# A change to a kernel

A Trainium2 kernel in raw Bass. Each change is traced through the code before it is run; then its result is given, and at the end why.

## The inputs

From the reference program:

~~~python
D_MODEL = 2048
BATCH = 1
SEQ = 256
DEPTH = 1
DEC_BATCH = 1
DEC_SEQ = 1024
PAST_LEN = 512
GRID_W = 64
NA_HEADS = 16
HEAD_DIM = 64
NA_WIDTH = NA_HEADS * HEAD_DIM
POOL_WINDOWS = (2, 4, 8, 16)
N_POOL = len(POOL_WINDOWS)
POOL_WIDTH = D_MODEL // 2
POOL_GROUP = POOL_WIDTH // N_POOL
MIX_WIDTH = NA_WIDTH + POOL_WIDTH
IN_WIDTH = 3 * NA_WIDTH + POOL_WIDTH
NA_MAX_ROWS = 8
NA_COLS = 16
Q_BLOCK_ROWS_MAX = 8
Q_BLOCK_COLS = 16
CTX_Q_BLOCK = 128
N_EXPERTS = 16
EC_CAPACITY_FACTOR = 2
D_EXPERT = 1024
N_MOD = 6
RMS_EPS = 1e-6
NEG_INF = -1e30
kernel_name = "hybrid_na_pool_ec_diffusion_step"
_drawn_inputs = setup_inputs
def setup_inputs(seed: int = 0) -> dict:
    key = jax.random.key(seed)
    ks = jax.random.split(key, 20)
    nrm = lambda k, shape, s: jax.random.normal(k, shape, jnp.float32) * s
    return {
        'x_prompt': nrm(ks[0], (BATCH, SEQ, D_MODEL), 1.0),
        'x_sample': nrm(ks[1], (DEC_BATCH, DEC_SEQ, D_MODEL), 1.0),
        'cache_k': nrm(ks[2], (DEC_BATCH, DEPTH, PAST_LEN, NA_HEADS, HEAD_DIM), 1.0),
        'cache_v': nrm(ks[3], (DEC_BATCH, DEPTH, PAST_LEN, NA_HEADS, HEAD_DIM), 1.0),
        'c': nrm(ks[4], (DEC_BATCH, D_MODEL), 1.0),
        'c_ctx': nrm(ks[5], (D_MODEL,), 1.0),
        'w_mod': nrm(ks[6], (DEPTH, D_MODEL, N_MOD * D_MODEL), D_MODEL ** -0.5),
        'b_mod': nrm(ks[7], (DEPTH, N_MOD * D_MODEL), 0.02),
        'norm_mix': 1.0 + nrm(ks[8], (DEPTH, D_MODEL), 0.02),
        'norm_ffn': 1.0 + nrm(ks[9], (DEPTH, D_MODEL), 0.02),
        'w_in': nrm(ks[10], (DEPTH, D_MODEL, IN_WIDTH), D_MODEL ** -0.5),
        'rpb': nrm(ks[11], (DEPTH, NA_HEADS, 2 * NA_MAX_ROWS - 1, 2 * NA_COLS - 1), 0.1),
        'w_pool': nrm(ks[12], (DEPTH, N_POOL, POOL_GROUP, POOL_GROUP), POOL_GROUP ** -0.5),
        'pool_scale': 1.0 + nrm(ks[13], (DEPTH, POOL_WIDTH), 0.1),
        'w_out': nrm(ks[14], (DEPTH, MIX_WIDTH, D_MODEL), MIX_WIDTH ** -0.5),
        'w_router': nrm(ks[15], (DEPTH, D_MODEL, N_EXPERTS), D_MODEL ** -0.5),
        'w_gate': nrm(ks[16], (DEPTH, N_EXPERTS, D_MODEL, D_EXPERT), D_MODEL ** -0.5),
        'w_up': nrm(ks[17], (DEPTH, N_EXPERTS, D_MODEL, D_EXPERT), D_MODEL ** -0.5),
        'w_down': nrm(ks[18], (DEPTH, N_EXPERTS, D_EXPERT, D_MODEL), D_EXPERT ** -0.5),
        'norm_final': 1.0 + nrm(ks[19], (D_MODEL,), 0.02),
    }
def setup_inputs(seed=0):
    import zlib
    import numpy as np
    out = dict(_drawn_inputs(seed))
    spreads = {}
    factors = {'norm_mix': 2.837,
     'rpb': 8.0,
     'norm_final': 8.427,
     'cache_k': 8.0,
     'cache_v': 8.0,
     'norm_ffn': 4.887}
    for name, (base, spread) in spreads.items():
        noise = np.random.default_rng([zlib.crc32(name.encode()), seed]).standard_normal(out[name].shape)
        drawn = base * np.exp(spread * noise) if base else spread * noise
        out[name] = __import__('jax').numpy.asarray(drawn.astype(out[name].dtype))
    for name, factor in factors.items():
        out[name] = (out[name] * factor).astype(out[name].dtype)
    return out
~~~

## The kernel

This version passes the check below. Parts that the changes do not touch are left out, as marked.

~~~python
from contextlib import ExitStack
import numpy as np
import concourse.bass as bass
from concourse import mybir
ACT = mybir.ActivationFunctionType
ALU = mybir.AluOpType
AX = mybir.AxisListType
F32 = mybir.dt.float32
F32R = mybir.dt.float32r
U32 = mybir.dt.uint32
ds = bass.ds
P = 128
D = 2048
KD = D // P
LAT, CTX = 1024, 256
TOK = LAT + CTX
PAST = 512
H, DH = 16, 64
# ... lines 19 to 25 left out
NKL = KR * KC
NKEY = NKL + PAST
E = 16
FE = 1024
KF = FE // P
CAP_L, CAP_C = 2 * LAT // E, 2 * CTX // E
CAP = CAP_L + CAP_C
# ... lines 33 to 36 left out
TPG = GT // P
CH = 4096
CW = CH // KD
AHEAD = 1
# ... lines 41 to 44 left out
def block_diffusion_step(nc, xcat, condT, bmodT, normmT, normfT, nfin, poolsT, w_mod, w_in, wpool,
# ... lines 46 to 50 left out
    mean_d = nc.dram_tensor("window_mean_less_u", [D - NA_W, TOK], F32, kind="Internal").ap()
    y_d = nc.dram_tensor("y_resid", [TOK, D], F32, kind="Internal").ap()
    xn_d = nc.dram_tensor("x_ffn_normed", [TOK, D], F32, kind="Internal").ap()
    with ExitStack() as top:
        def sem(name):
            return top.enter_context(nc.semaphore(name))
        def sb(name, shape, dt=F32):
            return top.enter_context(nc.sbuf_tensor(name, shape, dt))
        ps = top.enter_context(nc.psum_tensor("ps", [P, 8, 512], F32))
# ... lines 60 to 66 left out
        mulT = sb("mulT", [P, 2, KD])
        addT = sb("addT", [P, 2, KD])
# ... lines 69 to 72 left out
        with ExitStack() as route:
            top_route = route
            idxL = route.enter_context(nc.sbuf_tensor("idxL", [P, E + 1], U32))
            idxC = route.enter_context(nc.sbuf_tensor("idxC", [P, E + 1], U32))
            gL = route.enter_context(nc.sbuf_tensor("gL", [P, E], F32))
            gC = route.enter_context(nc.sbuf_tensor("gC", [P, E], F32))
            router(nc, sem, locals())
            experts(nc, sem, locals())
        final_norm(nc, sem, locals())
def w_chunk(w, col, width=CW):
    return w[:, ds(col, width)].rearrange("(k p) n -> p k n", p=P)
# ... lines 84 to 90 stand in the diff
    chunk_used = sem("m_chunk_used")
    row_made = sem("m_row_made")
    row_turned = sem("m_row_turned")
    mod_read = sem("m_mod_read")
    with nc.sbuf_tensor("m_raw", [P, 2, CH], F32) as raw, nc.sbuf_tensor("m_row", [2, 2, CW], F32) as row, \
            nc.Block() as block:
        @block.sync
        def _(sp):
# ... lines 99 to 101 left out
            for s in range(2):
                sp.dma_start(raw[:, s, :].rearrange("p (k n) -> p k n", k=KD),
                             w_chunk(v["w_mod"], s * CW)).then_inc(chunk_in[s], 16)
            with sp.Fori(1, NCH // 2) as i:
                for s in range(2):
                    sp.wait_ge(chunk_used, i * 2 + s - 1)
                    sp.dma_start(raw[:, s, :].rearrange("p (k n) -> p k n", k=KD),
                                 w_chunk(v["w_mod"], i * 2 * CW + s * CW)).then_inc(chunk_in[s], 16)
# ... lines 110 to 114 left out
        def _(pe):
            pe.wait_ge(cond_ready, 1)
            with pe.Fori(0, NCH // 2) as i:
                for s in range(2):
                    pe.wait_ge(chunk_in[s], i * 16 + 16)
                    pe.wait_ge(mod_read, i * 2 + s + 1)
                    for k in range(KD):
                        last = nc.tensor.matmul(ps[0:2, s, 0:CW], cT[:, k, :], raw[:, s, k * CW:k * CW + CW],
# ... lines 123 to 125 left out
                    for b in range(CW // P):
# ... lines 127 to 130 left out
        def _(dve):
            dve.wait_ge(consts_in, 80)
            nc.vector.memset(v["ones"][:], 1.0)
            nc.vector.memset(mulT[:], 0.0).then_inc(mod_read, 2)
            with dve.Fori(0, NCH // 2) as i:
                for s in range(2):
                    dve.wait_ge(chunk_used, i * 2 + s + 1)
                    nc.vector.tensor_copy(row[:, s, :], ps[0:2, s, 0:CW]).then_inc(row_made, 1)
                    dve.wait_ge(row_turned, i * 2 + s + 1)
                    nc.vector.tensor_tensor(modT[:, ds(i * 4 + s * 2, 2), :],
                                            ps[:, 2 + s, 0:4].rearrange("p (b c) -> p b c", c=2),
                                            bmod[:, ds(i * 4 + s * 2, 2), :], ALU.add).then_inc(mod_read, 1)
            dve.wait_ge(mod_read, NCH + 2)
            for c in range(2):
                nc.vector.tensor_copy(addT[:, c, :], modT[:, 0:KD, c])
                nc.vector.scalar_tensor_tensor(out=mulT[:, c, :], in0=modT[:, KD:2 * KD, c], scalar=1.0,
                                               in1=nmT[:], op0=ALU.add, op1=ALU.mult)
def input_projection(nc, sem, v):
    ps, ident, modT, bmod, cT, mulT, addT = (v[n] for n in ("ps", "ident", "modT", "bmod", "cT", "mulT", "addT"))
    xcat, projT, w_in, w_mod, ones = v["xcat"], v["projT"], v["w_in"], v["w_mod"], v["ones"]
    NCH = IN_W // CW
# ... lines 152 to 172 left out
    with ExitStack() as ctx:
        def sb(name, shape, dt=F32):
            return ctx.enter_context(nc.sbuf_tensor(name, shape, dt))
# ... lines 176 to 183 left out
        tmp = sb("p_tmp", [P, 2, 512])
        acc = sb("p_acc", [P, 2, CW])
        stat = sb("p_stat", [P, 2, 2])
        block = ctx.enter_context(nc.Block())
        def piece(t, s, q):
            b, half = divmod(q, 2)
            return t[:, s, :].rearrange("p (k n) -> p k n", k=KD)[:, half * 8:half * 8 + 8, b * P:b * P + P]
# ... lines 191 to 193 left out
        def _(sp):
            def load_w(g, n, s):
                sp.wait_ge(w_lo_made, g * (NCH * NP) + n * NP + NP)
                sp.dma_start(slot(raw, s), w_chunk(w_in, n * CW)).then_inc(w_loaded[s], 16)
            def load_mod(g, n):
                sp.wait_ge(mod_step, g * (2 * KD * NCH) + n * (2 * KD) + AHEAD)
                sp.dma_start(modraw[:].rearrange("p (k n) -> p k n", k=KD),
                             w_chunk(w_mod, g * (NCH * CW) + n * CW + MB0 * P)).then_inc(mod_in, 16)
            for s in (mod_step, mod_turned):
                sp.sem_inc(s, AHEAD)
            with sp.Fori(0, 2) as g:
                sp.wait_ge(mod_step, g * (2 * KD * NCH) + AHEAD)
                for t in range(TPG):
                    if t >= 2:
                        sp.wait_ge(x_turned, g * (4 * TPG) + 4 * (t - 1))
                    sp.dma_start(xt[:, t % 2, :], xcat[ds(g * GT + t * P, P), :]).then_inc(x_in[t % 2], 16)
# ... lines 210 to 259 left out
        def _(dve):
            for n, (what, credit) in enumerate(((piece_used, SLOTS), (w_lo_made, SLOTS), (sums_read, 4),
                                                (mod_read, 1))):
                nc.vector.memset(tmp[:, 0, 64 * n:64 * n + 64], 0.0).then_inc(what, credit)
            dve.wait_ge(mod_read, 1)
            def scale_tile(g, t):
                st = stat[:, t % 2, :]
                at = g * (3 * TPG) + 3 * t
                dve.wait_ge(x_square, g * TPG + t + 1)
                nc.vector.tensor_scalar(st[:, 0:1], st[:, 0:1], 1.0 / D, EPS, ALU.mult, ALU.add).then_inc(x_rms, 1)
                dve.wait_ge(x_rms, at + 2)
                nc.vector.reciprocal(st[:, 0:1], st[:, 1:2]).then_inc(x_rms, 1)
                dve.wait_ge(x_rms, at + 3)
                nc.vector.tensor_scalar(xt[:, t % 2, :], xt[:, t % 2, :], st[:, 0:1], None, ALU.mult
                                        ).then_inc(x_scaled, 1)
            def modulate_tile(g, t):
                c = g if t >= 3 else 0
                def multiply_add(b):
# ... lines 278 to 282 left out
                    t3 = tmp[:, b % 2, :].rearrange("p (k n) -> p k n", k=4)
# ... lines 284 to 286 left out
                    nc.vector.tensor_tensor(t3, t3, a, ALU.add).then_inc(h_step, 1)
                multiply_add(0)
                for b in range(4):
# ... lines 290 to 292 left out
                    nc.vector.tensor_tensor(hlo[:, 4 * b:4 * b + 4, t * P:t * P + P],
                                            tmp[:, b % 2, :].rearrange("p (k n) -> p k n", k=4),
                                            hhi[:, 4 * b:4 * b + 4, t * P:t * P + P].bitcast(F32),
                                            ALU.subtract).then_inc(h_made, 1)
            def make_lo(g, n, s):
                for q in range(NP):
                    dve.wait_ge(w_hi_made, g * (NCH * NP) + n * NP + (q + 1))
                    nc.vector.tensor_tensor(piece(wlo, s, q), piece(raw, s, q), piece(whi, s, q).bitcast(F32),
                                            ALU.subtract).then_inc(w_lo_made, 1)
            def copy_sum(g, n, b):
                dve.wait_ge(piece_used, g * (NCH * NP) + n * NP + (2 * b + 2 + SLOTS))
                dve.wait_ge(stored[b], g * (NCH * 16) + n * 16 + FIRST)
                for half in range(2):
                    nc.vector.tensor_copy(out_st[:, b, half * HT:half * HT + HT],
                                          ps[:, 2 * b + half, 0:HT]).then_inc(sums_read, 1)
            def mod_sums(g, n):
                dve.wait_ge(mod_in, g * (NCH * 16) + n * 16 + 16)
                dve.wait_ge(mod_turned, g * NCH + n + AHEAD)
                for k in range(KD):
                    for c in range(2):
# ... lines 313 to 315 left out
                        else:
                            dve.wait_ge(mod_step, g * (2 * KD * NCH) + n * (2 * KD) + 2 * (k - 1) + c + 1 + AHEAD)
# ... lines 318 to 321 left out
            def chunk(g, n, s, following=True):
# ... lines 323 to 327 left out
                dve.wait_ge(mod_turned, g * NCH + n + 1 + AHEAD)
                at = g * (2 * NCH) + n * 2 + MB0
                nc.vector.tensor_tensor(modT[:, ds(at, 2), :], ps[:, 4, 0:4].rearrange("p (b c) -> p b c", c=2),
                                        bmod[:, ds(at, 2), :], ALU.add).then_inc(mod_read, 1)
# ... lines 332 to 344 left out
        def _(pe):
            with pe.Fori(0, 2) as g:
# ... lines 347 to 358 left out
                with pe.Fori(0, NCH // 2) as i:
                    pe.wait_ge(h_made, g * (4 * TPG) + 4 * TPG)
                    for s in range(2):
                        for b in range(2):
                            pe.wait_ge(sums_read, g * (NCH * 4) + i * 8 + (s * 4 + 2 * b + 2))
                            for k in range(KD):
# ... lines 365 to 367 left out
                                wh = whi[:, s, k * CW + b * P:k * CW + b * P + P]
                                wl = wlo[:, s, k * CW + b * P:k * CW + b * P + P]
# ... lines 370 to 377 left out
                        pe.wait_ge(mod_step, g * (2 * KD * NCH) + i * (4 * KD) + (s + 1) * 2 * KD + AHEAD)
# ... lines 379 to 385 left out
def attention(nc, sem, v):
    ps, ident, projT = v["ps"], v["ident"], v["projT"]
# ... lines 388 to 414 left out
    turned = sem("a_turned")
# ... lines 416 to 438 left out
    with ExitStack() as ctx:
        def sb(name, shape, dt=F32):
            return ctx.enter_context(nc.sbuf_tensor(name, shape, dt))
        mask = sb("mask", [P, 6, NKL])
        brow = sb("brow", [P, 2, 16 * 48])
        bias = sb("bias", [P, 2, 6, NKL])
# ... lines 445 to 469 left out
        def rows(section, j, first=0, n=TOK):
            return projT[ds(j * P + section * NA_W, P), first:first + n]
        @block.sync
        def _(sp):
            def load_head(j, h):
                sp.wait_ge(q_lo_made, j * 2 + h)
                sp.wait_ge(k_lo_made, j * 2 + h)
                for half in range(2):
                    f = slice(half * DH, half * DH + DH)
                    sp.dma_start(qraw[f, :], projT[ds(j * P + h * DH, DH), :]).then_inc(kq_in, 16)
                    sp.dma_start(kraw[f, 0:TOK], projT[ds(j * P + (NA_W + h * DH), DH), :]).then_inc(kq_in, 16)
                    sp.dma_start(kraw[f, TOK:KCOL], v["kcT"][ds(j * P + h * DH, DH), :]).then_inc(kq_in, 16)
# ... lines 482 to 528 left out
        def _(pool):
# ... lines 530 to 535 left out
            def make_bias(j, h, first=False):
# ... lines 537 to 540 left out
                for rb in range(2):
                    for kind in range(3):
                        a0 = 4 * (1 - rb)
# ... lines 544 to 594 left out
        def _(act):
            def scale_q(j, h):
                act.wait_ge(kq_in, j * 192 + (96 * h + 96))
                act.wait_ge(q_lo_made, j * 2 + h)
                nc.scalar.activation(q8[:, 0:LAT].rearrange("p (b r c) -> p b r c", b=4, c=QC),
                                     qraw[:, 0:LAT].rearrange("p (r b c) -> p b r c", b=4, c=QC), ACT.Copy,
                                     scale=float(DH) ** -0.5).then_inc(q_scaled, 1)
# ... lines 602 to 840 left out
def output_projection(nc, sem, v):
    ps, ident, modT = v["ps"], v["ident"], v["modT"]
    xcat, w_out, y_d, mean_d, mixhi_d, mixlo_d = (v[n] for n in ("xcat", "w_out", "y_d", "mean_d", "mixhi_d", "mixlo_d"))
    NCH = D // CW
# ... lines 845 to 867 left out
    with nc.sbuf_tensor("gate_row", [P, 2, D], F32) as gate_row:
        with ExitStack() as ctx:
            def sb(name, shape, dt=F32):
                return ctx.enter_context(nc.sbuf_tensor(name, shape, dt))
# ... lines 872 to 932 left out
            def _(dve):
                for c in range(2):
                    for b in range(4):
                        dve.wait_ge(gate_turned, 4 * c + b + 1)
                        nc.vector.tensor_copy(gate_row[:, c, 512 * b:512 * b + 512], ps[:, b, :]).then_inc(gate_read, 1)
                dve.wait_ge(pool_consts, 32)
                for n in range(8):
                    for t, (t0, tn) in enumerate(THIRDS):
# ... lines 941 to 943 left out
                        nc.vector.tensor_scalar(pl[:, n % 2, t0:t0 + tn], ps[:, t, 0:tn], psc[:, n:n + 1], None,
                                                ALU.mult).then_inc(pooled_scaled, 1)
# ... lines 946 to 950 left out
        with ExitStack() as ctx:
            def sb(name, shape, dt=F32):
                return ctx.enter_context(nc.sbuf_tensor(name, shape, dt))
# ... lines 954 to 959 left out
            tmp = sb("o_tmp", [P, 2, CW])
# ... lines 961 to 967 left out
            def _(sp):
                def load_w(g, n, s):
                    sp.wait_ge(w_lo_made, g * (NCH * NP) + n * NP + NP)
                    sp.dma_start(slot(raw, s), w_chunk(w_out, n * CW)).then_inc(w_loaded[s], 16)
                sp.sem_inc(y_ready, AHEAD)
# ... lines 973 to 985 left out
            def _(pool):
                def store_y(g, n, s):
                    pool.wait_ge(y_ready, g * (NCH * TPG) + n * TPG + TPG + AHEAD)
# ... lines 989 to 1018 left out
            def _(dve):
                for n, (what, credit) in enumerate(((piece_used, 6), (tile_done, 2 * TPG), (w_lo_made, SLOTS),
                                                    (gated, TPG))):
                    nc.vector.memset(tmp[:, 0, 64 * n:64 * n + 64], 0.0).then_inc(what, credit)
# ... lines 1023 to 1029 left out
                def add_tile(g, n, t, s):
                    at = g * (NCH * TPG) + n * TPG + t
# ... lines 1032 to 1035 left out
                    dve.wait_ge(tile_done, at + 1 + 2 * TPG)
                    if s or t >= 2:
                        dve.wait_ge(y_ready, at - 1 + AHEAD)
                    else:
                        dve.wait_ge(y_ready, g * (NCH * TPG) + n * TPG + AHEAD)
                    nc.vector.tensor_tensor(tmp[:, m, :], ps[:, t, 0:CW],
                                            gate_row[:, ds(c, 1), ds(n * CW, CW)].rearrange("p a n -> p (a n)"),
                                            ALU.mult).then_inc(gated, 1)
                    dve.wait_ge(gated, at + 1 + TPG)
                    nc.vector.tensor_tensor(xy[:, s, t, :], xy[:, s, t, :], tmp[:, m, :], ALU.add).then_inc(y_ready, 1)
# ... lines 1046 to 1058 left out
            def _(pe):
                with pe.Fori(0, 2) as g:
                    with pe.Fori(0, NCH // 2) as i:
                        pe.wait_ge(mix_in, g * 128 + 128)
                        for s in range(2):
                            for t in range(TPG):
                                bank = ps[:, t, 0:CW]
                                pe.wait_ge(gated, g * (NCH * TPG) + i * (2 * TPG) + (s * TPG + t + 1))
                                for k in range(KD):
                                    if t == 0 and k % 4 == 0:
                                        pe.wait_ge(w_lo_made, g * (NCH * NP) + i * (2 * NP) + (s * NP + k // 4 + 1 + SLOTS))
                                    wh, wl = (w[:, s, k * CW:k * CW + CW] for w in (whi, wlo))
# ... lines 1071 to 1077 left out
def router(nc, sem, v):
    ps, ident, modT, nfT, mulT, addT = (v[n] for n in ("ps", "ident", "modT", "nfT", "mulT", "addT"))
# ... lines 1080 to 1101 left out
    with ExitStack() as ctx:
        def sb(name, shape, dt=F32):
            return ctx.enter_context(nc.sbuf_tensor(name, shape, dt))
# ... lines 1105 to 1163 left out
        def _(pe):
# ... lines 1165 to 1199 left out
            for n, (src, size) in enumerate(((topC, CAP_C), (numC, CAP_C), (topL, CAP_L), (numL, CAP_L))):
                if n % 2 == 0:
                    pe.wait_ge(pick_step, PICKS_C if n == 0 else PICKS)
                nc.tensor.transpose(ps[0:size, 4 + n // 2, (n % 2) * E:(n % 2) * E + E], src[:], ident[0:E, 0:E]
                                    ).then_inc(slots_turned, 1)
        @block.vector
        def _(dve):
            for c in range(2):
                nc.vector.scalar_tensor_tensor(out=mulT[:, c, :], in0=modT[:, 4 * KD:5 * KD, c], scalar=1.0,
                                               in1=nfT[:], op0=ALU.add, op1=ALU.mult).then_inc(consts_made, 1)
                nc.vector.tensor_copy(addT[:, c, :], modT[:, 3 * KD:4 * KD, c]).then_inc(consts_made, 1)
            dve.wait_ge(consts_in, 16)
            dve.wait_ge(consts_made, 4)
            for c in range(2):
                nc.vector.tensor_tensor(wrm[:, c], wr[:], mulT[:, c, :].unsqueeze(2).broadcast_to([P, KD, E]),
                                        ALU.mult).then_inc(consts_made, 1)
            def scale_tile(t):
                st = stat[:, t % 2, :]
                dve.wait_ge(y_square, t + 1)
                nc.vector.tensor_scalar(st[:, 0:1], st[:, 0:1], 1.0 / D, EPS, ALU.mult, ALU.add).then_inc(y_rms, 1)
# ... lines 1220 to 1222 left out
                nc.vector.tensor_scalar(yt[:, t % 2, :], yt[:, t % 2, :], st[:, 0:1], None, ALU.mult
                                        ).then_inc(y_scaled, 1)
            def add_shift(t):
                dve.wait_ge(logits_done, t + 2)
                nc.vector.tensor_scalar(logitsT[:, t * P:t * P + P], ps[0:E, 4 + t % 2, 0:P],
                                        shift_l[:, cond[t]:cond[t] + 1], None, ALU.add).then_inc(logits_read, 1)
# ... lines 1229 to 1240 left out
            nc.vector.tensor_tensor(soft[:], lt, red[:].unsqueeze(2).broadcast_to([P, NT, E]), ALU.subtract
                                    ).then_inc(soft_step, 1)
            dve.wait_ge(exps_made, 1)
            nc.vector.tensor_reduce(red[:], soft[:], AX.X, ALU.add).then_inc(soft_step, 1)
# ... lines 1245 to 1247 left out
            nc.vector.tensor_tensor(soft[:], soft[:], inv[:].unsqueeze(2).broadcast_to([P, NT, E]), ALU.mult
# ... lines 1249 to 1255 left out
            for aff, top, place, num, first, cap in ((affC, topC, placeC, numC, LAT, CAP_C),
                                                     (affL, topL, placeL, numL, 0, CAP_L)):
                for r in range(0, cap, 8):
                    if r:
                        dve.wait_ge(pick_step, done)
                    nc.vector.max(top[:, r:r + 8], aff[:]).then_inc(pick_step, 1)
                    dve.wait_ge(pick_step, done + 1)
                    nc.vector.max_index(place[:, r:r + 8], top[:, r:r + 8], aff[:]).then_inc(pick_step, 1)
                    dve.wait_ge(pick_step, done + 2)
                    nc.vector.match_replace(aff[:], top[:, r:r + 8], aff[:], -1.0).then_inc(pick_step, 1)
# ... lines 1266 to 1268 left out
                nc.vector.tensor_scalar(num[:], num[:], float(first), None, ALU.add).then_inc(pick_step, 1)
                done += 2
                dve.wait_ge(pick_step, done)
            for size, bank, gates, idx in ((CAP_C, 4, v["gC"], v["idxC"]), (CAP_L, 5, v["gL"], v["idxL"])):
                dve.wait_ge(slots_turned, 2 * (bank - 3))
                nc.vector.tensor_copy(gates[0:size, :], ps[0:size, bank, 0:E])
                nc.vector.tensor_copy(idx[0:size, 0:E], ps[0:size, bank, E:2 * E])
                nc.vector.tensor_copy(idx[0:size, E:E + 1], ps[0:size, bank, 2 * E - 1:2 * E])
def experts(nc, sem, v):
    ps, ident, modT, mulT, addT = (v[n] for n in ("ps", "ident", "modT", "mulT", "addT"))
    y_d, xn_d, idxL, idxC, gL, gC = (v[n] for n in ("y_d", "xn_d", "idxL", "idxC", "gL", "gC"))
    NUP = 2 * FE // CW
    DW = CH // KF
    ND = D // DW
    NCH = NUP + ND
# ... lines 1284 to 1286 left out
    LO_COLS = 256
    NGR = 6
    GROUPS = [(3 * r, min(3 * r + 3, KD)) for r in range(NGR)]
# ... lines 1290 to 1293 left out
    xs_turned = sem("e_xs_turned")
    xs_step = sem("e_xs_step")
    xs_hi = sem("e_xs_hi")
    xs_made = sem("e_xs_made")
    w_loaded = [sem(f"e_w_loaded{s}") for s in range(2)]
    w_hi_made = sem("e_w_hi_made")
    w_lo_made = sem("e_w_lo_made")
    piece_used = sem("e_piece_used")
    sum_read = sem("e_sum_read")
    sum_copied = sem("e_sum_copied")
    silu_made = sem("e_silu_made")
    h_made = sem("e_h_made")
# ... lines 1306 to 1311 stand in the diff
        def sb(name, shape, dt=F32):
            return ctx.enter_context(nc.sbuf_tensor(name, shape, dt))
        gate_row = sb("e_gate_row", [P, 2, D])
        raw = sb("e_raw", [P, 2, CH])
        whi = sb("e_whi", [P, 2, CH], F32R)
        wlo = sb("e_wlo", [P, 2, CH], F32R)
        xg_l = sb("e_xg_l", [P, D])
        xg_c = sb("e_xg_c", [CAP_C, D])
        xs = sb("e_xs", [P, KD, 2 * CAP], F32R)
        tmp = sb("e_tmp", [P, 2, 3, CAP])
        gsum = sb("e_gsum", [P, 2, CAP])
        usum = sb("e_usum", [P, 2, CAP])
        gact = sb("e_gact", [P, 2, CAP])
        hf = sb("e_hf", [P, 2, CAP])
        h = sb("e_h", [P, KF, 2 * CAP], F32R)
        ys_l = sb("e_ys_l", [P, D])
        ys_c = sb("e_ys_c", [CAP_C, D])
        index_l = sb("e_index_l", [P, 1], U32)
# ... lines 1330 to 1336 stand in the diff
                b, half = divmod(q, 2)
                return t[:, c % 2, :].rearrange("p (k n) -> p k n", k=KD)[:, half * 8:half * 8 + 8, b * P:b * P + P]
            return t[:, c % 2, q * 1024:q * 1024 + 1024].rearrange("p (k n) -> p k n", k=8)
        @block.sync
        def _(sp):
            for s in (h_made, sum_read, ys_made):
                sp.sem_inc(s, AHEAD)
            with sp.Fori(0, E) as e:
                for c in range(NCH):
                    if c < NUP:
                        w, col, kb, width = v["w_up" if c % 2 else "w_gate"], (c // 2) * CW, KD, CW
                    else:
                        w, col, kb, width = v["w_down"], (c - NUP) * DW, KF, DW
                    sp.wait_ge(w_lo_made, e * EP + c * NP + NP)
                    sp.dma_start(raw[:, c % 2, :].rearrange("p (k n) -> p k n", k=kb),
                                 w[ds(e, 1), :, col:col + width].rearrange("a (k p) n -> p (a k) n", p=P)
                                 ).then_inc(w_loaded[c % 2], 16)
        @block.gpsimd
        def _(pool):
            def set_index(e):
                nc.gpsimd.tensor_copy(index_l[:], idxL[:, ds(e, 1)]).then_inc(index_set, 1)
                nc.gpsimd.tensor_copy(index_c[:], idxC[0:CAP_C, ds(e, 1)]).then_inc(index_set, 1)
            def carry_waits():
                nc.gpsimd.tensor_tensor(carried[:], ident[:, 0:1], ident[:, 0:1], ALU.add)
# ... lines 1361 to 1365 left out
            def add_to_y(e, indices_set):
                set_index(e)
                pool.wait_ge(index_set, indices_set)
                pool.wait_ge(ys_made, e * (2 * ND) + 2 * ND + AHEAD)
                carry_waits()
                for rows, index in ((ys_l, index_l), (ys_c, index_c)):
                    nc.gpsimd.indirect_dma_start(y_d, bass.IndirectOffsetOnAxis(index[:, 0:1], 0), rows[:], None,
                                                 compute_op=ALU.add).then_inc(scattered, 16)
            pool.dma_start(ys_l[:, 0:KD], v["normfT"]).then_inc(scattered, 16)
# ... lines 1375 to 1377 left out
            with pool.Fori(0, E - 1) as e:
                pool.wait_ge(xs_turned, e * NGR + NGR)
# ... lines 1380 to 1388 left out
            pool.wait_ge(scattered, 32 * E + FIRST)
        @block.scalar
        def _(act):
            def make_hi(e, c, pieces):
                for q in pieces:
                    if q == 0:
                        act.wait_ge(w_loaded[c % 2], e * (NCH * 8) + (c // 2) * 16 + 16)
                    recut = c % NCH in (0, 1, NUP, NUP + 1)
                    act.wait_ge(piece_used, e * EP + c * NP + (NP if recut else q + 1))
                    nc.scalar.activation(piece(whi, c, q), piece(raw, c, q), ACT.Copy).then_inc(w_hi_made, 1)
            def xs_high(n, groups):
                for r in groups:
                    k0, k1 = GROUPS[r]
                    act.wait_ge(xs_step, n * (4 * NGR) + 4 * r + 4)
                    nc.scalar.activation(xs[:, k0:k1, 0:CAP], tmp[:, r % 2, 0:k1 - k0, :], ACT.Copy
                                         ).then_inc(xs_hi, 1)
            def silu(e, j, b):
                act.wait_ge(sum_read, e * (2 * NUP) + 4 * j + b + 1 + AHEAD)
                nc.scalar.activation(gact[:, b, :], gsum[:, b, :], ACT.Silu).then_inc(silu_made, 1)
            def h_high(e, j, b):
                act.wait_ge(h_made, e * KF + 2 * j + b + 1 + AHEAD)
                nc.scalar.activation(h[:, 2 * j + b, 0:CAP], hf[:, b, :], ACT.Copy).then_inc(h_hi, 1)
            def expert(e, last=False):
                for c in range(NCH):
# ... lines 1413 to 1415 left out
                    if c < NUP:
# ... lines 1417 to 1419 left out
                                h_high(e, j - 1, 1)
                            silu(e, j, 0)
                        else:
                            silu(e, j, 1)
                            h_high(e, j, 0)
                    elif c == NUP:
                        h_high(e, KF // 2 - 1, 1)
                    if following:
                        make_hi(e, c + 1, (2, 3))
                    if c in (NUP + 1, NUP + 2) and not last:
                        xs_high(e + 1, range(3) if c == NUP + 1 else range(3, NGR))
            make_hi(0, 0, range(NP))
            xs_high(0, range(NGR))
            with act.Fori(0, E - 1) as e:
                expert(e)
            expert(E - 1, True)
        @block.vector
        def _(dve):
            nc.vector.memset(tmp[:, 0, 0, :], 0.0).then_inc(piece_used, SLOTS)
            nc.vector.memset(tmp[:, 0, 1, :], 0.0).then_inc(w_lo_made, SLOTS)
            for c in range(2):
                for b in range(4):
                    dve.wait_ge(gate_turned, 4 * c + b + 1)
                    nc.vector.tensor_copy(gate_row[:, c, 512 * b:512 * b + 512], ps[:, 4 + b, :]).then_inc(gate_read, 1)
            def make_lo(e, c, pieces):
                for q in pieces:
                    dve.wait_ge(w_hi_made, e * EP + c * NP + (q + 1))
                    nc.vector.tensor_tensor(piece(wlo, c, q), piece(raw, c, q), piece(whi, c, q).bitcast(F32),
                                            ALU.subtract).then_inc(w_lo_made, 1)
            def build_xs(n, groups):
                for r in groups:
                    k0, k1 = GROUPS[r]
                    nk = k1 - k0
                    turned = ps[:, r % 3, 0:nk * CAP].rearrange("p (k n) -> p k n", k=nk)
                    t3 = tmp[:, r % 2, 0:nk, :]
                    dve.wait_ge(xs_turned, n * NGR + r + 1)
                    if r >= 2:
                        dve.wait_ge(xs_made, n * NGR + r - 1)
                    else:
                        dve.wait_ge(xs_made, n * NGR)
                    parts = ((0, slice(0, CAP_L), CAP_L), (1, slice(CAP_L, CAP), CAP_C))
                    for c, at, size in parts:
                        nc.vector.tensor_tensor(t3[:, :, at], turned[:, :, at],
                                                mulT[:, c, k0:k1].unsqueeze(2).broadcast_to([P, nk, size]), ALU.mult
                                                ).then_inc(xs_step, 1)
                    for c, at, size in parts:
                        dve.wait_ge(xs_step, n * (4 * NGR) + 4 * r + c + 1)
                        nc.vector.tensor_tensor(t3[:, :, at], t3[:, :, at],
                                                addT[:, c, k0:k1].unsqueeze(2).broadcast_to([P, nk, size]), ALU.add
                                                ).then_inc(xs_step, 1)
                    dve.wait_ge(xs_hi, n * NGR + r + 1)
                    nc.vector.tensor_tensor(xs[:, k0:k1, CAP:2 * CAP], t3, xs[:, k0:k1, 0:CAP].bitcast(F32),
                                            ALU.subtract).then_inc(xs_made, 1)
            def add_halves(e, j, what, b):
                bank = 2 * what + b
                dve.wait_ge(piece_used, e * EP + (2 * j + what) * NP + 2 * b + 2 + SLOTS)
                if what and j:
                    dve.wait_ge(h_made, e * KF + 2 * (j - 1) + b + 1 + AHEAD)
                elif what:
                    dve.wait_ge(h_made, e * KF + AHEAD)
                out = (gsum, usum)[what][:, b, :]
                nc.vector.tensor_copy(out, ps[:, bank, CAP:2 * CAP]).then_inc(sum_copied, 1)
                dve.wait_ge(sum_copied, e * (2 * NUP) + 4 * j + bank + 1)
                nc.vector.tensor_tensor(out, out, ps[:, bank, 0:CAP], ALU.add).then_inc(sum_read, 1)
            def multiply(e, j, b):
                dve.wait_ge(silu_made, e * KF + 2 * j + b + 1)
                dve.wait_ge(sum_read, e * (2 * NUP) + 4 * j + 2 + b + 1 + AHEAD)
# ... lines 1487 to 1501 stand in the diff
                    if following:
                        make_lo(e, c + 1, (0, 1))
                    if c < NUP:
                        j = c // 2
                        if c % 2 == 0:
                            if j:
                                h_low(e, j - 1, 1)
                            add_halves(e, j, 0, 0)
                        else:
                            add_halves(e, j, 1, 0)
                            multiply(e, j, 0)
                    elif c == NUP:
# ... lines 1514 to 1521 stand in the diff
                        make_lo(e, c + 1, (2, 3))
                    if c < NUP:
                        if c % 2 == 0:
                            add_halves(e, j, 0, 1)
                        else:
                            h_low(e, j, 0)
                            add_halves(e, j, 1, 1)
                            multiply(e, j, 1)
                    elif c in (NUP + 1, NUP + 2) and not last:
                        build_xs(e + 1, range(3) if c == NUP + 1 else range(3, NGR))
                scale_ys(e, ND - 1)
            make_lo(0, 0, range(NP))
            build_xs(0, range(NGR))
            with dve.Fori(0, E - 1) as e:
                expert(e)
            expert(E - 1, True)
        @block.tensor
        def _(pe):
            for c in range(2):
                for b in range(4):
                    if c:
                        pe.wait_ge(gate_read, b + 1)
                    for k in range(4):
                        col = modT[:, 5 * KD + 4 * b + k, c:c + 1].broadcast_to([P, P])
                        last = nc.tensor.matmul(ps[:, 4 + b, k * P:k * P + P], col, ident[:], start=True, stop=True)
                    last.then_inc(gate_turned, 1)
            def turn_xs(n, groups, banks_free):
                pe.wait_ge(gathered, n * 32 + 32)
                for r in groups:
                    k0, k1 = GROUPS[r]
                    if r >= 3:
                        pe.wait_ge(xs_step, n * (4 * NGR) + 4 * (r - 3) + 4)
                    elif banks_free is not None and r == 0:
                        pe.wait_ge(sum_read, banks_free + AHEAD)
                    for k in range(k0, k1):
                        at = (k - k0) * CAP
                        nc.tensor.transpose(ps[:, r % 3, at:at + CAP_L], xg_l[:, k * P:k * P + P], ident[:])
                        last = nc.tensor.transpose(ps[:, r % 3, at + CAP_L:at + CAP], xg_c[:, k * P:k * P + P],
                                                   ident[0:CAP_C, 0:CAP_C])
                    last.then_inc(xs_turned, 1)
            def expert(e, last_expert=False):
                for c in range(NCH):
                    s = c % 2
                    done = e * EP + c * NP + SLOTS
                    if c < NUP:
                        j = c // 2
                        if c == 0:
                            pe.wait_ge(xs_made, e * NGR + NGR)
                            pe.wait_ge(sum_read, e * (2 * NUP) + AHEAD)
                        for b in range(2):
                            bank = ps[:, 2 * s + b, :]
                            if j:
                                pe.wait_ge(sum_read, e * (2 * NUP) + 4 * (j - 1) + 2 * s + b + 1 + AHEAD)
                            for k in range(KD):
                                if k % 8 == 0:
                                    pe.wait_ge(w_lo_made, done + 2 * b + k // 8 + 1)
                                at = k * CW + b * P
                                parts = [(whi, 2 * CAP), (wlo, LO_COLS)]
                                for w, cols in parts if k < KD - 1 else parts[::-1]:
                                    last = nc.tensor.matmul(bank[:, 0:cols], w[:, s, at:at + P], xs[:, k, 0:cols],
                                                            start=(k == 0 and w is whi),
                                                            stop=(k == KD - 1 and w is whi))
                                if k % 8 == 7:
# ... lines 1585 to 1591 stand in the diff
                                pe.wait_ge(h_lo, e * KF + k + 1)
# ... lines 1593 to 1603 stand in the diff
                            turn_xs(e + 1, range(3) if d == 0 else range(3, NGR), (e + 1) * (2 * NUP))
            turn_xs(0, range(NGR), None)
            pe.wait_ge(gate_read, 8)
            with pe.Fori(0, E - 1) as e:
                expert(e)
            expert(E - 1, True)
def final_norm(nc, sem, v):
# ... lines 1611 to 1619 left out
    with ExitStack() as ctx:
        def sb(name, shape, dt=F32):
            return ctx.enter_context(nc.sbuf_tensor(name, shape, dt))
        gain = sb("f_gain", [P, D])
        yt = sb("f_yt", [P, SL, D])
        out = sb("f_out", [P, SL, D])
        junk = sb("f_junk", [P, 2, D])
# ... lines 1627 to 1629 left out
        def _(sp):
            for t in range(NT):
# ... lines 1632 to 1634 left out
                if t == 0:
                    sp.dma_start(gain[:], nfin.broadcast_to([P, D])).then_inc(gain_in, 16)
        @block.gpsimd
        def _(pool):
            for t in range(NT):
                pool.wait_ge(y_made, t + 1)
                rows = v["y_sample"][t * P:t * P + P, :] if t * P < LAT else v["y_prompt"][t * P - LAT:t * P - LAT + P, :]
                pool.dma_start(rows, out[:, t % SL, :]).then_inc(stored[t % SL], 16)
# ... lines 1643 to 1655 left out
        def _(dve):
            dve.wait_ge(gain_in, 16)
            for t in range(NT):
                st = stat[:, t % 2, :]
                dve.wait_ge(y_square, t + 1)
                nc.vector.tensor_scalar(st[:, 0:1], st[:, 0:1], 1.0 / D, EPS, ALU.mult, ALU.add).then_inc(y_rms, 1)
# ... lines 1662 to 1666 left out
                nc.vector.scalar_tensor_tensor(out=out[:, t % SL, :], in0=yt[:, t % SL, :], scalar=st[:, 0:1],
                                               in1=gain[:], op0=ALU.mult, op1=ALU.mult).then_inc(y_made, 1)
# ... lines 1669 to 1671 left out
OUT_SHAPES = [(CTX, D), (LAT, D), (CTX, NA_W), (CTX, NA_W)]
# ... lines 1673 to 1684 left out
def inverse_counts():
    rows = []
    for w in POOLW:
# ... lines 1688 to 1691 left out
        rows.append(np.concatenate(row))
    return np.stack(rows).astype(np.float32)
# ... lines 1694 to 1702 left out
def host_layout(x_prompt, x_sample, cache_k, cache_v, c, c_ctx, w_mod, b_mod, norm_mix, norm_ffn, w_in, rpb,
# ... lines 1704 to 1711 left out
    a['nfin'] = norm_final.reshape(1, D)
# ... lines 1713 to 1739 left out
~~~

## The check

Each version is built for the chip and then run in the instruction-level simulator with its race detector on. The run must end, and the outputs must be finite and agree with the reference within bounds. A version can fail by a data race, a semaphore race, a deadlock, NaN or inf, wrong values, a read of memory that it has not written, or a refusal by the build. The simulator fills memory that was never written with NaN and refuses most reads of bytes that still belong to an earlier tile. The race detector takes semaphore waits and drains, with what follows from them, as order. Queue order serves between TensorE's matmuls and transposes, except in the row-tile case below; on another engine it does not order a compute instruction's write after an earlier compute instruction's read, whatever the distance. It also counts as data races, when nothing orders them, two engines on one PSUM bank and 32-partition quadrant, reads included; two matmuls from different row tiles of one tiling mode into one bank and quadrant; and two Pool instructions in which different Q7 cores both read or both write the same 16 partitions, the cores being counted from each operand's start partition. A wait on an engine's compute instruction covers its earlier compute instructions. Most reads of SBUF or PSUM bytes last written under another tensor's name are refused, padding included.

## Change 1, to the kernel above

~~~diff
--- before.py
+++ after.py
@@ -84,7 +84,7 @@
 def mod_first(nc, sem, v):
     ps, ident, modT, bmod, cT, nmT, mulT, addT = (v[n] for n in
                                                   ("ps", "ident", "modT", "bmod", "cT", "nmT", "mulT", "addT"))
-    NCH = 2 * D // CW
+    NCH = 6 * D // CW
     consts_in = sem("m_consts_in")
     chunk_in = [sem(f"m_chunk_in{s}") for s in range(2)]
     cond_ready = sem("m_cond_ready")
@@ -1306,6 +1306,7 @@
     h_hi = sem("e_h_hi")
     h_lo = sem("e_h_lo")
     ys_made = sem("e_ys_made")
+    parts_made = sem("e_parts_made")
     affinity_set = sem("e_affinity_set")
     scattered = sem("e_scattered")
     with ExitStack() as ctx:
@@ -1330,7 +1331,8 @@
         index_c = sb("e_index_c", [CAP_C, 1], U32)
         carried = sb("e_carried", [P, 1])
         aff_l = sb("e_aff_l", [P, 1])
-        aff_c = sb("e_aff_c", [CAP_C, 1])
+        aff_c = sb("e_aff_c", [2 * CAP_C, 1])
+        parts_c = sb("e_parts_c", [2 * CAP_C, DW])
         block = ctx.enter_context(nc.Block())
         def piece(t, c, q):
             if c % NCH < NUP:
@@ -1487,15 +1489,24 @@
                 nc.vector.tensor_tensor(hf[:, b, :], gact[:, b, :], usum[:, b, :], ALU.mult).then_inc(h_made, 1)
             def h_low(e, j, b):
                 dve.wait_ge(h_hi, e * KF + 2 * j + b + 1)
-                nc.vector.tensor_tensor(h[:, 2 * j + b, CAP:2 * CAP], hf[:, b, :],
-                                        h[:, 2 * j + b, 0:CAP].bitcast(F32), ALU.subtract).then_inc(h_lo, 1)
+                hk = h[:, 2 * j + b, :]
+                nc.vector.tensor_tensor(hk[:, CAP + CAP_C:2 * CAP], hf[:, b, 0:CAP_L], hk[:, 0:CAP_L].bitcast(F32),
+                                        ALU.subtract)
+                nc.vector.tensor_tensor(hk[:, CAP:CAP + CAP_C], hf[:, b, CAP_L:CAP], hk[:, CAP_L:CAP].bitcast(F32),
+                                        ALU.subtract).then_inc(h_lo, 1)
             def scale_ys(e, d):
                 dve.wait_ge(piece_used, e * EP + (NUP + d) * NP + NP + SLOTS)
-                for c, (ys, aff, size) in enumerate(((ys_l, aff_l, CAP_L), (ys_c, aff_c, CAP_C))):
-                    cols = slice(d * DW, d * DW + DW)
-                    nc.vector.scalar_tensor_tensor(out=ys[:, cols], in0=ps[0:size, 4 + (d % 2) * 2 + c, :],
-                                                   scalar=aff[:, 0:1], in1=gate_row[0:size, c, cols], op0=ALU.mult,
-                                                   op1=ALU.mult).then_inc(ys_made, 1)
+                cols = slice(d * DW, d * DW + DW)
+                nc.vector.scalar_tensor_tensor(out=ys_l[:, cols], in0=ps[:, 4 + (d % 2) * 2, :], scalar=aff_l[:, 0:1],
+                                               in1=gate_row[:, 0, cols], op0=ALU.mult, op1=ALU.mult
+                                               ).then_inc(ys_made, 1)
+                dve.wait_ge(ys_made, e * (2 * ND) + 2 * d + AHEAD)
+                nc.vector.scalar_tensor_tensor(out=parts_c[:], in0=ps[0:2 * CAP_C, 5 + (d % 2) * 2, :],
+                                               scalar=aff_c[:, 0:1], in1=gate_row[0:2 * CAP_C, 1, cols],
+                                               op0=ALU.mult, op1=ALU.mult).then_inc(parts_made, 1)
+                dve.wait_ge(parts_made, e * ND + d + 1)
+                nc.vector.tensor_tensor(ys_c[:, cols], parts_c[0:CAP_C, :], parts_c[CAP_C:2 * CAP_C, :], ALU.add
+                                        ).then_inc(ys_made, 1)
             def expert(e, last=False):
                 for c in range(NCH):
                     following = c < NCH - 1 or not last
@@ -1514,8 +1525,10 @@
                         h_low(e, KF // 2 - 1, 1)
                         dve.wait_ge(scattered, e * 32 + FIRST)
                         nc.vector.tensor_copy(aff_l[:], gL[:, ds(e, 1)]).then_inc(affinity_set, 1)
-                        nc.vector.tensor_copy(aff_c[:], gC[0:CAP_C, ds(e, 1)]).then_inc(affinity_set, 1)
-                        dve.wait_ge(affinity_set, e * 2 + 2)
+                        for half in range(2):
+                            nc.vector.tensor_copy(aff_c[half * CAP_C:(half + 1) * CAP_C, :], gC[0:CAP_C, ds(e, 1)]
+                                                  ).then_inc(affinity_set, 1)
+                        dve.wait_ge(affinity_set, e * 3 + 3)
                     else:
                         scale_ys(e, c - NUP - 1)
                     if following:
@@ -1585,7 +1598,7 @@
                                     last.then_inc(piece_used, 1)
                     else:
                         d = c - NUP
-                        bl, bc = (ps[:, 4 + (d % 2) * 2, :], ps[0:CAP_C, 5 + (d % 2) * 2, :])
+                        bl, bc = ps[:, 4 + (d % 2) * 2, :], ps[0:2 * CAP_C, 5 + (d % 2) * 2, :]
                         pe.wait_ge(ys_made, e * (2 * ND) + (2 * (d - 1) if d >= 2 else 0) + AHEAD)
                         for k in range(KF):
                             if d == 0:
@@ -1593,11 +1606,13 @@
                             if k % 2 == 0:
                                 pe.wait_ge(w_lo_made, done + k // 2 + 1)
                             wh, wl = (w[:, s, k * DW:k * DW + DW] for w in (whi, wlo))
-                            for bank, a0, size in ((bl, 0, CAP_L), (bc, CAP_L, CAP_C)):
-                                hh, hl = (h[:, k, a:a + size] for a in (a0, CAP + a0))
-                                for i, (x, w) in enumerate(((hh, wh), (hh, wl), (hl, wh))):
+                            latent_hi, context, latent_lo = (h[:, k, slice(*at)] for at in (
+                                (0, CAP_L), (CAP_L, CAP + CAP_C), (CAP + CAP_C, 2 * CAP)))
+                            for bank, products in ((bl, ((latent_hi, wh), (latent_hi, wl), (latent_lo, wh))),
+                                                   (bc, ((context, wh), (context, wl)))):
+                                for i, (x, w) in enumerate(products):
                                     last = nc.tensor.matmul(bank, x, w, start=(k == 0 and i == 0),
-                                                            stop=(k == KF - 1 and i == 2))
+                                                            stop=(k == KF - 1 and i == len(products) - 1))
                             if k % 2 == 1:
                                 last.then_inc(piece_used, 1)
                         if d < 2 and not last_expert:
~~~

### Trace

1. The hunks, in order.
 - `mod_first`: `NCH` goes from `2 * D // CW` to `6 * D // CW`. This touches the chunk loops, `chunk_in`, `mod_read`, `modT` and `bmod`.
 - A new semaphore, `parts_made`.
 - `aff_c` grows to 64 partitions, and `parts_c` [64, DW] is new.
 - `h_low` is split in two and the low halves of `h` change places.
 - `scale_ys`: the context part goes PSUM bank 5 or 7 -> `parts_c` -> `ys_c`.
 - The affinity copies become three per expert, with the wait at `e * 3 + 3`.
 - PE: `bc` takes 64 partitions.
 - PE: the context product uses one 64-column stationary operand and two products per `k`.

2. Does the longer modulation loop run out of bounds or break a count? CW = 4096/16 = 256, so NCH goes from 16 to 48 and `Fori` runs i = 0..23. The last chunk is at column 23*512 + 256 = 12032 and ends at 12288 = 6*D, the width of `w_mod`. The last `modT` index is 23*4 + 2 = 94, covering 94..95. `input_projection` already writes `ds(at, 2)` at g*32 + n*2 + MB0; with 32 blocks made by the old first stage, it ends at 95 too. Those blocks are now computed twice, with the same products and bias. `mod_read` gets 2 + 48 = 50, equal to `NCH + 2`. In the SP loop at i = 1, s = 0, the wait is `chunk_used` >= 1, the use of slot 0; at i = 23, s = 1 it is 46, the previous use of slot 1. The counts close. The DMA that fills `bmod` is in lines left out.

3. Space: DW = 4096/8 = 512, so `parts_c` takes 2048 bytes per partition. The large expert buffers sum to about 187,136 bytes before it and 189,184 after. The usable size by the Trainium skill's SBUF page is about 208 KiB, so more than 20 KB is left for the small tensors. The total number of semaphores cannot be formed from the printed lines; growth is one.

4. The layout of `h`, with CAP_L = 128, CAP_C = 32, CAP = 160. ACT writes the high parts: latent 0:128, context 128:160. The new `h_low` writes context low to 160:192 and latent low to 192:320. PE reads `latent_hi` 0:128, `context` 128:192 and `latent_lo` 192:320. Every read column is written under the name `h`. Output rows 0:32 of the context bank hold high*w and rows 32:64 hold low*w, for `wh` and `wl`. Their sum is the old three products plus low*low, a tiny improvement. The values agree.

5. Does the first `h_low` instruction, without an increment, escape the order? The second increments `h_lo`, and a wait on it covers the earlier instruction on DVE. PE waits `h_lo >= e*KF + k + 1` before each k. The later overwrite of `hf` by `multiply` comes after a `sum_copied` wait in `add_halves`: for b = 1, `add_halves(e, j, 0, 0)`; for b = 0, `add_halves(e, j, 1, 1)`. A DVE increment issued after both reads is thus awaited, which closes that overwrite.

6. PSUM: `bc` is 64 partitions by 512 fp32, one bank. `start` is at k = 0, i = 0, covering quadrants 0 and 1, and `stop` is at k = 7, i = 1. With d = 2, PE returns to banks 4 and 5 after `ys_made >= 8e + 3`: the credit 1, `ys_l` and `ys_c` of d = 0. That `ys_c` add runs after `parts_made`, so the read of bank 5 is done. For d = 0 the wait is 8e + 1, all of the prior expert. No bank conflict appears.

7. Can `parts_c` be overwritten while the previous add reads it? Before writing, DVE waits `ys_made >= 8e + 2d + 1`. At e = 0, d = 0 that is 1. At e = 0, d = 1 it is 3: credit, `ys_l` d0, `ys_c` d0. At e = 14, d = 3 it is 119, which includes the `ys_c` of d = 2. PE's own first wait needs SP's credit before any DVE increment can exist, so the credit cannot be supplied by a later one. `parts_made` is e*4 + d + 1, reaching 64 at e = 15, d = 3; it orders the write before the add.

8. `aff_c`: both halves are written before the wait at 3e + 3, with three increments per expert. Partitions 0:32 and 32:64 receive the same gates, so both partial rows are scaled alike. The previous expert's reads were covered by its `parts_made` waits. Other users of `affinity_set`, if any, would be in left-out lines. The copy from quadrant 0 to quadrant 1 has one input.

9. Is each new operand legal? `h_low` has inputs from partition 0 in both places. The `scalar_tensor_tensor` reads PSUM from 0, with `aff_c` and `gate_row` from 0. The last instruction is `nc.vector.tensor_tensor(ys_c[:, cols], parts_c[0:CAP_C, :], parts_c[CAP_C:2 * CAP_C, :], ALU.add)`. Its SBUF inputs start at partitions 0 and 32, in different quadrants. The Trainium skill's VectorE page says that the compiler back end compares the start partitions of the SBUF inputs of `tensor_tensor` and refuses the instruction with NCC_IBIR297 when they differ. Neither input is in PSUM and neither is a pointer scalar, so no exception named there applies.

10. Would it hang if the build accepted it? By that page's trn2 model, the second read interface of this add is on quadrant 1. The following `make_lo`, STT or copy instructions read through it on quadrant 0, and the next such add is itself held because its input quadrant differs. The hang clause is not met, so an accepting build would lead on to a correct run.

11. Weighing: the counts, the layout, the banks and the reuse of `parts_c` close. What remains is one operand pair, certain on every schedule and met at build time, before any run. The forecast is a refusal by the build at the `ys_c` add; the residual doubt is whether this build applies that back-end check, and without it the version should pass.

Verdict before the run: the build refuses it (chance of passing: 36 in 100).

### Result

The version failed with a data race.

~~~text
RaceCondition: Serialization hazard (Vector (DVE) instruction with SBUF inputs in different quadrants then Vector (DVE) read through the second SBUF read interface): the earlier instruction is DVE instruction #3691 and engine DVE is only synchronized with DVE instructions through #3690 when the current instruction issues; the earlier instruction's two SBUF tensor inputs start in different quadrants (groups of 32 partitions), the current one has two SBUF tensor inputs or may run in a two-port perf mode (trn2: and reads a quadrant of the earlier one's second input), and the engine does not wait until it is empty before any instruction after the earlier one, the current one included: it can hang.
Earlier instruction:
I-8050 : DVE TensorTensor wait:S[e_parts_made]>=R[DVE_tmp_8047] out=[dt.float32@e_ys_c_set:[[2048, 32], [1, 512]]] in=[dt.float32@e_parts_c_set:[[512, 32], [1, 512]], dt.float32@e_parts_c_set+16384:[[512, 32], [1, 512]]] op=AluOpType.add  update:S[e_ys_made]++1
Current instruction:
I-8054 : DVE TensorTensor wait:S[e_w_hi_made]>=R[DVE_tmp_8051] out=[dt.float32r@e_wlo_set+2048:[[8192, 128], [1, 1024]]] in=[dt.float32@e_raw_set+2048:[[8192, 128], [1, 1024]], dt.float32@e_whi_set+2048:[[8192, 128], [1, 1024]]] op=AluOpType.subtract  update:S[e_w_lo_made]++1
~~~

## Trying a fix

Step 9 finds the operand pair but expects a build refusal, and step 10 wrongly rules out the hang. The earlier instruction, I-8050, is the `ys_c` add: its inputs are `parts_c` at partitions 0 and 32 (offset 16384 = 32 * 512), so its second read covers quadrant 1. The current one, I-8054, is `make_lo`, whose second input `whi` starts in quadrant 0 but spans 128 partitions, quadrant 1 included. Its wait on `e_w_hi_made` does not cover the add, DVE instruction #3691; order reaches only #3690. The change's new add sets this off. A repair must start both SBUF inputs in one quadrant. A wait after the add would leave the pair mismatched; scaling each half separately, with both outputs starting at partition 0, removes it.

~~~diff
--- before.py
+++ after.py
@@ -1333,5 +1333,5 @@
         aff_l = sb("e_aff_l", [P, 1])
         aff_c = sb("e_aff_c", [2 * CAP_C, 1])
-        parts_c = sb("e_parts_c", [2 * CAP_C, DW])
+        parts_c = sb("e_parts_c", [CAP_C, DW])
         block = ctx.enter_context(nc.Block())
         def piece(t, c, q):
@@ -1502,10 +1502,11 @@
                                                ).then_inc(ys_made, 1)
                 dve.wait_ge(ys_made, e * (2 * ND) + 2 * d + AHEAD)
-                nc.vector.scalar_tensor_tensor(out=parts_c[:], in0=ps[0:2 * CAP_C, 5 + (d % 2) * 2, :],
-                                               scalar=aff_c[:, 0:1], in1=gate_row[0:2 * CAP_C, 1, cols],
-                                               op0=ALU.mult, op1=ALU.mult).then_inc(parts_made, 1)
-                dve.wait_ge(parts_made, e * ND + d + 1)
-                nc.vector.tensor_tensor(ys_c[:, cols], parts_c[0:CAP_C, :], parts_c[CAP_C:2 * CAP_C, :], ALU.add
-                                        ).then_inc(ys_made, 1)
+                for half, part in enumerate((ys_c[:, cols], parts_c[:])):
+                    at = slice(half * CAP_C, (half + 1) * CAP_C)
+                    nc.vector.scalar_tensor_tensor(out=part, in0=ps[at, 5 + (d % 2) * 2, :],
+                                                   scalar=aff_c[at, 0:1], in1=gate_row[at, 1, cols],
+                                                   op0=ALU.mult, op1=ALU.mult).then_inc(parts_made, 1)
+                dve.wait_ge(parts_made, e * (2 * ND) + 2 * d + 2)
+                nc.vector.tensor_tensor(ys_c[:, cols], ys_c[:, cols], parts_c[:], ALU.add).then_inc(ys_made, 1)
             def expert(e, last=False):
                 for c in range(NCH):
~~~

Both inputs of the add now start at partition 0, and each scaling instruction takes all its inputs from one quadrant. `parts_made` rises by two per `d`, to 128 at the end, matching its wait. The wait on `ys_made` still guards `parts_c`, and the one on `scattered` guards `ys_c`. No space is added. The scaling that reads partition 32 and writes partition 0 is new; unrun later experts may also hide a fault. Both risks look small. Chance of passing: 88 in 100.

The patched version passed the check.

The run confirms that no race remains in this check; the patched version was not run on a chip. The patch cures the fault: no printed VectorE instruction now has two SBUF inputs that start in different quadrants, and no wait is spent on covering the add. The try's "A repair must start both SBUF inputs in one quadrant" is too strict: by the page's hang clause, a wait on the add before the `make_lo` would also have ended the exposure, though the pair would still be one that the page says the compiler back end refuses. The 64-column context product stays. What is given up is the single scaling over 64 partitions, now two instructions per `d`.

## Why change 1 failed

The deciding rule is the trn2 hang clause on the Trainium skill's VectorE page: mismatched start quadrants, second reads that share a quadrant, and no wait, DRAIN or held instruction in time. The subtraction is not held, since both its inputs and its output start in quadrant 0, as do the add's first input and its output, and the add has no pointer scalar. Before the change, `scale_ys` took its SBUF inputs from partition 0, so no such pair existed. By that model a chip can hang too (not run).

The trace in hindsight. Step 10 went wrong: "The following `make_lo`, STT or copy instructions read through it on quadrant 0". It compared start quadrants, but the page's hang clause asks whether the second reads share a quadrant.

Its claim that "the next such add is itself held because its input quadrant differs" agrees with the page's model: `held` tests every input against `R`, which is quadrant 0 there, and the add's second input starts in quadrant 1. But that hold comes too late to protect the `make_lo` in between. Listing the waits from the add to that `make_lo` would have shown only `w_hi_made`.

Step 9 found the right operand pair, but took the back end's NCC_IBIR297 as a refusal by this build, a doubt that step 11 admitted; the build reached the race detector instead. Step 11's fallback, that an accepting build should pass, rested on step 10. The recounted totals hold: 48 chunks, 50 for `mod_read`, 119, 64 and 187,136 bytes.

To carry over. When a change adds a VectorE instruction with two SBUF tensor inputs starting in different quadrants, test each later VectorE instruction until a wait on the new one, an explicit DRAIN or a held instruction: on trn2, compare all quadrants that the second reads cover, not only where they start. A later instruction's second read is its second SBUF tensor input or, in a 2-port perf mode, its only one.
